# A change to a kernel

A Trainium2 kernel in raw Bass. Each change is traced through the code before it is run; then its result is given, and at the end why.

## The inputs

From the reference program:

~~~python
D_MODEL = 1024
BATCH = 1
SEQ = 256
DEPTH = 1
CHUNK = 64
Q_BLOCK = 128
A_HEADS = 8
A_HEAD_DIM = 64
A_WIDTH = A_HEADS * A_HEAD_DIM
IDX_HEADS = 8
IDX_DIM = 64
IDX_TOPK_MAX = 256
B_HEADS = 4
B_QK_DIM = 64
B_V_DIM = 128
B_QK_WIDTH = B_HEADS * B_QK_DIM
B_WIDTH = B_HEADS * B_V_DIM
MIX_WIDTH = A_WIDTH + B_WIDTH
IN_WIDTH = 3 * A_WIDTH + IDX_HEADS * IDX_DIM + IDX_DIM + IDX_HEADS + 2 * B_QK_WIDTH + 2 * B_WIDTH
REL_BUCKETS = 32
REL_MAX_DIST = 128
N_EXPERTS = 32
TOP_K = 4
D_FF = 1024
SWIGLU_LIMIT = 7.0
SWIGLU_ALPHA = 1.702
ROPE_BASE = 10000.0
RMS_EPS = 1e-5
LN_EPS = 1e-6
kernel_name = "hybrid_dsa_retention_moe_block"
_drawn_inputs = setup_inputs
def setup_inputs(seed: int = 0) -> dict:
    key = jax.random.key(seed)
    ks = jax.random.split(key, 16)
    f32 = jnp.float32
    def nrm(k, shape, scale):
        return jax.random.normal(k, shape, f32) * scale
    return {
        "x": nrm(ks[0], (BATCH, SEQ, D_MODEL), 1.0),
        "norm1_gain": 1.0 + nrm(ks[1], (DEPTH, D_MODEL), 0.02),
        "w_in": nrm(ks[2], (DEPTH, D_MODEL, IN_WIDTH), D_MODEL ** -0.5),
        "rel_bias": nrm(ks[3], (REL_BUCKETS, A_HEADS), 0.5),
        "idx_k_ln_gain": 1.0 + nrm(ks[4], (DEPTH, IDX_DIM), 0.02),
        "idx_k_ln_bias": nrm(ks[5], (DEPTH, IDX_DIM), 0.02),
        "ret_gn_gain": 1.0 + nrm(ks[6], (DEPTH, B_WIDTH), 0.02),
        "w_out": nrm(ks[7], (DEPTH, MIX_WIDTH, D_MODEL), MIX_WIDTH ** -0.5),
        "norm2_gain": 1.0 + nrm(ks[8], (DEPTH, D_MODEL), 0.02),
        "w_router": nrm(ks[9], (DEPTH, D_MODEL, N_EXPERTS), D_MODEL ** -0.5),
        "b_router": nrm(ks[10], (DEPTH, N_EXPERTS), 0.01),
        "w_mlp1": nrm(ks[11], (DEPTH, N_EXPERTS, D_MODEL, 2 * D_FF), D_MODEL ** -0.5),
        "b_mlp1": nrm(ks[12], (DEPTH, N_EXPERTS, 2 * D_FF), 0.01),
        "w_mlp2": nrm(ks[13], (DEPTH, N_EXPERTS, D_FF, D_MODEL), D_FF ** -0.5),
        "b_mlp2": nrm(ks[14], (DEPTH, N_EXPERTS, D_MODEL), 0.01),
        "final_gain": 1.0 + nrm(ks[15], (D_MODEL,), 0.02),
    }
def setup_inputs(seed=0):
    import zlib
    import numpy as np
    out = dict(_drawn_inputs(seed))
    spreads = {}
    factors = {'b_mlp1': 8.0, 'b_mlp2': 8.0, 'final_gain': 2.863}
    for name, (base, spread) in spreads.items():
        noise = np.random.default_rng([zlib.crc32(name.encode()), seed]).standard_normal(out[name].shape)
        drawn = base * np.exp(spread * noise) if base else spread * noise
        out[name] = jnp.asarray(drawn.astype(out[name].dtype))
    for name, factor in factors.items():
        out[name] = (out[name] * factor).astype(out[name].dtype)
    return out
~~~

## The kernel

This version passes the check below. Parts that the changes do not touch are left out, as marked.

~~~python
import numpy as np
import concourse.bass as bass
from concourse import mybir
from contextlib import ExitStack
F32 = mybir.dt.float32
BF16 = mybir.dt.bfloat16
I32 = mybir.dt.int32
ALU = mybir.AluOpType
ACT = mybir.ActivationFunctionType
AX = mybir.AxisListType
P = 128
D = 1024
S = 256
TT = S // P
KD = D // P
CH = 64
AH, DH = 8, 64
BH, BV = 4, 128
TOPK_KEYS = 64
NE, TOPK, FF = 32, 4, 1024
SLOTS = 64
# ... lines 22 to 28 left out
FAR = 1024.0
# ... lines 30 to 34 left out
def constants():
    ident = np.eye(P, dtype=np.float32)
# ... lines 37 to 46 left out
    before = (np.arange(P)[:, None] < np.arange(P)[None, :]).astype(np.float32)
    ones = np.ones((P, P), np.float32)
    slot = np.tile(np.arange(SLOTS, dtype=np.float32), (P, 1))
    pick = (np.arange(P)[:, None] % NE == np.arange(NE)[None, :]).astype(np.float32)
# ... lines 51 to 54 left out
def hybrid_block(nc, x, norm1_gain, w_in, rel_bias, idx_k_ln_gain, idx_k_ln_bias, ret_gn_gain, w_out,
# ... lines 56 to 58 left out
    with ctx:
        def sb(name, shape, dt=F32):
            return ctx.enter_context(nc.sbuf_tensor(name, shape, dt))
        def sem(name):
            return ctx.enter_context(nc.semaphore(name))
        w1r = sb("w1r", [P, 16, 2048])
        w2r = sb("w2r", [P, 4, 2048])
        acc = sb("acc", [P, TT, D])
        h2 = sb("h2", [P, TT, D])
        arena = sb("arena", [P, 5888])
        bias3 = sb("bias3", [96, 3072], BF16)
        small = sb("small", [P, 224])
        ident, slotn, pick = small[:, 0:128], small[:, 128:192], small[:, 192:224]
        sel_z = sb("sel_z", [96, 2, SLOTS], BF16)
# ... lines 73 to 80 stand in the diff
        one_ready = sem("one_ready"); zeros_ready = sem("zeros_ready")
        n_sweeps = sb("n_sweeps", [1, 1], I32)
        def carve(region, at, shape):
            n = int(np.prod(shape))
            v = region[:, at:at + n]
            if len(shape) == 2:
                v = v.rearrange("p (a b) -> p a b", a=shape[0])
            if len(shape) == 3:
                v = v.rearrange("p (a b c) -> p a b c", a=shape[0], b=shape[1])
            return v
        w2flat = w2r[:, :, :].rearrange("p a b -> p (a b)")
        low = w1r[:, 8:12, :].rearrange("p a b -> p (a b)")
        high = w1r[:, 12:16, :].rearrange("p a b -> p (a b)")
# ... lines 94 to 109 left out
        wout = carve(low, 0, [KD, D])
        qaT, kaT = carve(high, 0, [4, S]), carve(high, 1024, [4, S])
# ... lines 112 to 120 stand in the diff
        L = carve(arena, 2048, [AH, KW])
        bsrc = carve(arena, 2048, [3072])
        gain_rows, ln_rows = carve(arena, 1620, [P]), carve(arena, 1748, [P])
        kiT = carve(arena, 5120, [S])
        zeros = carve(arena, 5120, [S])
        kiw = carve(arena, 5376, [TT, 72])
        kin = carve(arena, 5520, [TT, P])
        x2T = carve(arena, 2048, [KD, S])
        lg, lw = carve(arena, 5120, [TT, 40]), carve(arena, 5200, [TT, 40])
# ... lines 130 to 136 stand in the diff
        hgT = carve(arena, 1280, [2, 4, P])
        glu, lin, sig = (carve(arena, 2304 + 512 * i, [512]) for i in range(3))
        ysb = carve(arena, 3840, [2, 512])
        gT = carve(arena, 4864, [2, S])
        actT = carve(arena, 5376, [4, P])
        fgb = w1r[:, 0, 0:1024]
# ... lines 143 to 149 stand in the diff
        bias_in = sem("bias_in"); bias_ready = sem("bias_ready"); bias_hi = sem("bias_hi"); bias_left = sem("bias_left"); bias_mid = sem("bias_mid"); pool_chain = sem("pool_chain")
        squared = sem("squared"); ms_ready = sem("ms_ready"); root_ready = sem("root_ready")
# ... lines 152 to 154 left out
        rank_first = sem("rank_first"); ranked = sem("ranked")
# ... lines 156 to 161 left out
        idx_mm = sem("idx_mm"); idx_relu = sem("idx_relu"); idx_added = sem("idx_added")
# ... lines 163 to 167 left out
        va_sb = sem("va_sb")
        log_mm = sem("log_mm"); log_sb = sem("log_sb"); nmax_ready = sem("nmax_ready")
        exp_done = sem("exp_done"); p_norm = sem("p_norm"); p_tr = sem("p_tr"); pT_act = sem("pT_act"); pT_dve = sem("pT_dve")
        pv_done = sem("pv_done"); mixA_sb = sem("mixA_sb")
        half_mm = sem("half_mm"); out_mm = sem("out_mm"); x2_ready = sem("x2_ready")
        h2_ready = sem("h2_ready"); x2_tr = sem("x2_tr"); x2T_act = sem("x2T_act"); x2T_dve = sem("x2T_dve"); wr_ready = sem("wr_ready"); route_mm = sem("route_mm")
        top_ready = sem("top_ready"); ex_done = sem("ex_done"); chosen_ready = sem("chosen_ready")
# ... lines 175 to 181 stand in the diff
        hg_sb = sem("hg_sb"); hg_tr = sem("hg_tr"); hgT_sb = sem("hgT_sb")
        z_read = sem("z_read"); glu_ready = sem("glu_ready");
# ... lines 184 to 192 left out
        w1_v = w_mlp1[0].rearrange("e (c p i a) f -> e c i p (a f)", c=2, p=P, i=2)
# ... lines 194 to 197 left out
        def _(sp):
            def load_win(c):
                if c >= 4:
                    sp.wait_ge(proj_done, c - 2)
                sp.dma_start(win[c % 4], win_v[:, :, CHUNK_COL[c]:CHUNK_COL[c] + 512]).then_inc(win_in[c % 4], 16)
            def load_w1(e, i, pair):
                sp.dma_start(w1r[:, 2 * pair:2 * pair + 2, :].rearrange("p a f -> p (a f)"), w1_v[e, i // 2, i % 2]).then_inc(w1_in[pair], 16)
            def load_w2(e, c):
                sp.dma_start(w2r[:, 2 * c:2 * c + 2, :].rearrange("p a f -> p (a f)"), w2_v[e, c]).then_inc(w2_in[c], 16)
            sp.dma_start(acc[:, 0, :], x_v[:, 0]).then_inc(x_in[0], 16)
            sp.dma_start(acc[:, 1, :], x_v[:, 1]).then_inc(x_in[1], 16)
            sp.dma_start(wki, win_v[:, :, 2048:2120]).then_inc(wki_in, 16)
            load_win(0)
            sp.dma_start(bsrc[0:32, 0:2048], b_mlp1[0]).then_inc(bias_in, 16)
            sp.dma_start(bsrc[0:32, 2048:3072], b_mlp2[0]).then_inc(bias_in, 16)
            load_win(1)
# ... lines 214 to 226 stand in the diff
            sp.wait_ge(L_ready, 4)
            sp.wait_ge(qkbT_tr, 2)
# ... lines 229 to 235 left out
            sp.dma_start(wout[:, 0:4], w_out[0].rearrange("(k p) n -> p k n", p=P)[:, 0:4]).then_inc(wout_in, 16)
            sp.wait_ge(log_mm, 4)
# ... lines 238 to 251 stand in the diff
                    load_w1(e, i, 4 * par + i)
            def next_w2(base, e):
# ... lines 254 to 284 left out
            sp.dma_start(fgb, final_gain.rearrange("(a d) -> a d", a=1).to_broadcast((P, D))).then_inc(fg_in, 16)
# ... lines 286 to 290 left out
        def _(pool):
            chain = [0]
            def link(ins):
                chain[0] += 1
                ins.then_inc(pool_chain, 1)
                pool.wait_ge(pool_chain, chain[0])
            for half in (slice(0, 64), slice(64, 128)):
                pool.dma_start(ln_rows[0:1, half], idx_k_ln_gain).then_inc(ln_in, 16)
# ... lines 299 to 304 stand in the diff
            raw = qkb.rearrange("p t (g n) -> p t g n", n=32)
            for dst, which in ((xcos, 0), (xsin, 1)):
                for tt in range(TT):
                    tab = rot[:, which, tt:tt + 1, :].to_broadcast((P, 16, 32))
# ... lines 309 to 313 left out
            nc.gpsimd.tensor_tensor(q4[:, :, 1, :], c4[:, :, 1, :], s4[:, :, 0, :], ALU.add).then_inc(rotated, 1)
            pool.wait_ge(relT_out, 16)
            pool.wait_ge(bias_ready, 1)
            t = rel_dram.tensor
            pool.dma_start(L[:, :, 0:P], bass.AP(t, S - 1, [[REL - 1, P], [P * REL, AH], [1, P]])).then_inc(relb_in, 16)
            pool.dma_start(L[:, :, P:KW], bass.AP(t, P - 1, [[REL - 1, P], [P * REL, AH], [1, S]])).then_inc(relb_in, 16)
# ... lines 320 to 326 left out
        def _(act):
# ... lines 328 to 330 left out
            act.dma_start(gain_rows[12:20, :], norm2_gain[0].rearrange("(k p) -> k p", p=P)).then_inc(gain_in, 16)
# ... lines 332 to 334 left out
            for t in range(TT):
# ... lines 336 to 338 left out
                nc.scalar.activation(square, acc[:, t, :], ACT.Square, accum_out=st[:, t:t + 1]).then_inc(squared, 1)
# ... lines 340 to 369 left out
            nc.scalar.activation(qbT, ps[:, 4, :].rearrange("p (h n) -> p h n", h=2), ACT.Copy).then_inc(qkbT_sb, 1)
            act.wait_ge(qkbT_tr, 2)
            nc.scalar.activation(kbT, ps[:, 5, :].rearrange("p (h n) -> p h n", h=2), ACT.Copy).then_inc(qkbT_sb, 1)
            act.wait_ge(row_mm, 1)
            nc.scalar.activation(rstd_row, ps[:, 6, 0:S], ACT.Copy).then_inc(row_sb, 1)
            act.wait_ge(bias_left, 1)
            nc.scalar.activation(bias3[32:64, :], bsrc[32:64, :], ACT.Copy).then_inc(bias_mid, 1)
            act.wait_ge(bias_left, 2)
            nc.scalar.activation(bias3[64:96, :], bsrc[64:96, :], ACT.Copy).then_inc(bias_ready, 1)
# ... lines 379 to 382 left out
            nc.scalar.activation(qaT[:, 2:4, :], ps[:, 3, :].rearrange("p (g n) -> p g n", g=2), ACT.Copy).then_inc(qa_act, 1)
# ... lines 384 to 391 left out
            def pT_out(h):
                act.wait_ge(p_tr, h + 1)
                if h >= 4:
                    act.wait_ge(pv_done, (h - 4) // 2 + 1)
                nc.scalar.activation(pT[:, h % 4, :], ps[:, 4 + h % 2, 0:KW], ACT.Copy).then_inc(pT_act, 1)
# ... lines 397 to 399 left out
            for t in range(TT):
                nc.scalar.activation(va[:, t, :], ps[:, 2 + t, :], ACT.Copy, scale=st[:, 6 + t:7 + t]).then_inc(va_sb, 1)
            for h in range(0, AH, 2):
                pT_out(h)
            nc.scalar.activation(spare[:, 0:1], spare[:, 1:2], ACT.Sqrt)
# ... lines 405 to 411 stand in the diff
                    act.wait_ge(squared, 2 + 2 * t + c)
                nc.scalar.activation(x2n[:, 0:512], acc[:, t, 512 * c:512 * c + 512], ACT.Square,
                                     accum_out=st[:, 100 + 2 * t + c:101 + 2 * t + c]).then_inc(squared, 1)
            def root2(t):
                act.wait_ge(first_half, t + 1)
# ... lines 417 to 441 stand in the diff
                    act.wait_ge(act_ready, base + e)
                nc.scalar.activation(sig, glu, ACT.Sigmoid, scale=1.702).then_inc(sig_ready, 1)
            def take_act(base, e):
                act.wait_ge(act_tr, base + e + 1)
                nc.scalar.activation(actT, ps[:, 7, :].rearrange("p (c n) -> p c n", c=4), ACT.Copy).then_inc(actT_sb, 1)
            def take_y(base, e, par):
# ... lines 448 to 451 left out
                nc.scalar.activation(ysb[hi:hi + 64, 1, :], ps[hi:hi + 64, 5, :], ACT.Copy).then_inc(y_sb, 1)
            def take_gT(half_base, m):
                act.wait_ge(gT_tr, half_base + m + 1)
                nc.scalar.activation(gT, ps[:, 6, :].rearrange("p (a n) -> p a n", a=2), ACT.Copy).then_inc(gT_sb, 1)
            def step(base, hb, m, par, first=False, last=False):
                e = 2 * m + par
# ... lines 458 to 464 stand in the diff
                    take_gT(hb, m)
                if last and par == 1:
# ... lines 467 to 474 stand in the diff
                    step(base, hb, m, 0)
                    step(base, hb, m, 1)
                m = NE // 2 - 1
                step(base, hb, m, 0)
# ... lines 479 to 485 stand in the diff
                with act.Fori(1, n) as r:
                    sweep(act.snap(r * NE), act.snap(r * (NE // 2)))
# ... lines 488 to 495 left out
        def _(dve):
            v = nc.vector
            chain = [0]
            def link(ins):
                chain[0] += 1
                ins.then_inc(dve_chain, 1)
                dve.wait_ge(dve_chain, chain[0])
# ... lines 503 to 506 left out
            v.tensor_copy(cols[:, 0:20], ps[:, 2, 384:404]).then_inc(cols_sb, 1)
            dve.wait_ge(cols_sb, 1)
            for g in range(4):
                t, k = g // 2, 4 * (g % 2)
                dve.wait_ge(xt_done, g + 1)
                v.tensor_tensor(hT[:, k:k + 4, P * t:P * t + P], ps[:, 4 + g, :].rearrange("p (k n) -> p k n", k=4),
                                cols[:, k:k + 4].rearrange("p (k a) -> p k a", a=1).to_broadcast((P, 4, P)),
                                ALU.mult).then_inc(hT_ready, 1)
# ... lines 515 to 528 left out
            v.tensor_scalar(st[:, 26:28], mv[:, :, 1], LN_EPS, None, ALU.add).then_inc(ms_ready, 1)
            dve.wait_ge(root_ready, 2)
            link(v.reciprocal(st[:, 30:32], st[:, 28:30]))
            for t in range(TT):
                v.tensor_scalar(kin[:, t, :].rearrange("p (a n) -> p a n", a=2),
                                kiw[:, t, 0:64].rearrange("p (a n) -> p a n", a=1).to_broadcast((P, 2, 64)),
                                mv[:, t, 0:1], st[:, 30 + t:31 + t], ALU.subtract, ALU.mult).then_inc(kin_ready, 1)
            for t in range(TT):
# ... lines 537 to 542 stand in the diff
            v.tensor_scalar(kiT, ps[:, 4, 0:S], cols[:, LNG:LNG + 1], cols[:, LNB:LNB + 1], ALU.mult, ALU.add).then_inc(kiT_sb, 1)
            for h in range(AH):
# ... lines 545 to 552 left out
                ins.then_inc(idx_added, 1)
                dve.wait_ge(idx_added, h + 1)
# ... lines 555 to 568 left out
            v.tensor_scalar(left[:, 0:P], left[:, 0:P], -3.2e38, MASKED, ALU.is_gt, ALU.mult).then_inc(mask_ready, 1)
            v.tensor_scalar(left[:, P:KW], left[:, P:KW], -3.2e38, MASKED, ALU.is_gt, ALU.mult).then_inc(mask_ready, 1)
            dve.wait_ge(bias_hi, 1)
# ... lines 572 to 580 stand in the diff
                link(v.reciprocal(gb[:, t, :], gb[:, t, :]))
                v.scalar_tensor_tensor(gb[:, t, :], ps[:, t, :], st[:, 6 + t:7 + t], gb[:, t, :], ALU.mult, ALU.mult).then_inc(g_silu, 1)
            dve.wait_ge(dec_in, 16)
            for h in range(BH):
                dve.wait_ge(ret_s, h // 2 + 1)
                v.tensor_tensor(sT[:, h, :], ps[:, 4 + h, 0:KW], dec[:, h, :], ALU.mult).then_inc(sT_sb, 1)
# ... lines 587 to 595 left out
            v.tensor_scalar(st[:, 80:88], gm[:, :, 1], LN_EPS, None, ALU.add).then_inc(ms_ready, 1)
            dve.wait_ge(root_ready, 3)
            link(v.reciprocal(st[:, 80:88], st[:, 88:96]))
            for t in range(TT):
# ... lines 600 to 604 left out
                v.tensor_tensor(yb[:, t, :], yb[:, t, :], gb[:, t, :], ALU.mult).then_inc(yb_ready, 1)
            dve.wait_ge(proj_done, 7)
            dve.wait_ge(row_sb, 1)
            for b in range(2):
                v.tensor_tensor(kaT[:, 2 * b:2 * b + 2, :], ps[:, b, :].rearrange("p (g n) -> p g n", g=2),
                                rstd_row.rearrange("p (a n) -> p a n", a=1).to_broadcast((P, 2, S)), ALU.mult).then_inc(ka_sb, 1)
            for b in range(2):
                dve.wait_ge(ob_tr, b + 1)
                v.tensor_tensor(mixT[:, 4 + 2 * b:6 + 2 * b, :], ps[:, 6 + b, :].rearrange("p (k n) -> p k n", k=2),
                                cols[:, GN + 2 * b:GN + 2 * b + 2].rearrange("p (k a) -> p k a", a=1).to_broadcast((P, 2, S)),
                                ALU.mult).then_inc(mixB_sb, 1)
            for h in range(AH):
# ... lines 617 to 619 left out
                v.scalar_tensor_tensor(L[:, h, P:KW], ps[:, 4 + h % 4, P:KW], st[:, 99:100], L[:, h, P:KW], ALU.mult, ALU.add).then_inc(log_sb, 1)
# ... lines 621 to 623 left out
                v.tensor_scalar(st[:, 16 + 2 * h:18 + 2 * h], st[:, 16 + 2 * h:18 + 2 * h], -1.0, None, ALU.mult).then_inc(nmax_ready, 1)
            for h in range(AH):
# ... lines 626 to 628 left out
                v.tensor_scalar(L[:, h, P:KW], L[:, h, P:KW], st[:, 49 + 2 * h:50 + 2 * h], None, ALU.mult).then_inc(p_norm, 1)
            def pT_out(h):
                dve.wait_ge(p_tr, h + 1)
# ... lines 632 to 640 left out
            def residual(t, c):
                dve.wait_ge(out_mm, 2 * t + c + 1)
                sl = acc[:, t, 512 * c:512 * c + 512]
                v.tensor_tensor(sl, ps[:, 2 * t + c, :], sl, ALU.add).then_inc(x2_ready, 1)
            def half2(t):
                dve.wait_ge(squared, 3 + 2 * t)
                v.tensor_scalar(st[:, 104 + t:105 + t], st[:, 100 + 2 * t:101 + 2 * t], 1.0 / D, RMS_EPS, ALU.mult, ALU.add).then_inc(first_half, 1)
# ... lines 648 to 665 stand in the diff
                v.tensor_scalar(chosen[:, t, :], lw[:, t, 0:NE], -3.2e38, None, ALU.is_lt).then_inc(chosen_ready, 1)
# ... lines 667 to 692 stand in the diff
            choose(1)
            place(1, rank_mm, 1)
            def gates():
                for t in range(TT):
                    dve.wait_ge(ex_done, t + 1)
                    link(v.reciprocal(st[:, 20 + t:21 + t], st[:, 10 + t:11 + t]))
# ... lines 699 to 719 stand in the diff
                for t in range(TT):
                    for which in range(2):
                        at = 64 * (par ^ which)
# ... lines 723 to 729 left out
            def swiglu(base, e, zb, free=True):
# ... lines 731 to 736 left out
                v.tensor_scalar(l3, z[:, :, :, 1], 7.0, -7.0, ALU.min, ALU.max).then_inc(z_read, 1)
                dve.wait_ge(z_read, base + e + 1)
                v.scalar_tensor_tensor(lin, lin, 1.0, glu, ALU.add, ALU.mult).then_inc(prod_ready, 1)
                dve.wait_ge(prod_ready, base + e + 1)
                dve.wait_ge(sig_ready, base + e + 1)
                v.tensor_tensor(lin, lin, sig, ALU.mult).then_inc(act_ready, 1)
# ... lines 743 to 749 left out
            def step(base, hb, m, par, first=False, last=False):
                e = 2 * m + par
                if not (last and par == 1):
                    one_hot(base, e + 1, 1 - par, free=not (first and par == 0))
                if not (first and par == 0):
# ... lines 755 to 760 stand in the diff
                    if par == 1:
                        gated_one_hot(base, hb, e + 1, m + 1, 0)
# ... lines 763 to 774 stand in the diff
                    step(base, hb, m, 1)
                m = NE // 2 - 1
                step(base, hb, m, 0)
                step(base, hb, m, 1, last=True)
                swiglu(base, NE - 1, 2)
                add_back(hb, NE // 2 - 1, 0)
                add_back(hb, NE // 2 - 1, 1, bank=0)
# ... lines 782 to 784 left out
            with dve.If(n > 1):
                with dve.Fori(1, n) as r:
                    v.tensor_scalar(rank[:, :, :], rank[:, :, :], -float(SLOTS), None, ALU.add).then_inc(shifted, 1)
# ... lines 788 to 791 left out
            for t in range(TT):
                dve.wait_ge(fin_sq, t + 1)
                v.tensor_scalar(st[:, 2 + t:3 + t], st[:, t:t + 1], 1.0 / D, RMS_EPS, ALU.mult, ALU.add).then_inc(fin_ms, 1)
                dve.wait_ge(fin_root, t + 1)
                link(v.reciprocal(st[:, 6 + t:7 + t], st[:, 4 + t:5 + t]))
                v.scalar_tensor_tensor(res[:, t, :], acc[:, t, :], st[:, 6 + t:7 + t], fgb, ALU.mult, ALU.mult).then_inc(res_ready, 1)
        @block.tensor
        def _(pe):
            mm = nc.tensor.matmul
# ... lines 801 to 872 left out
            for which in range(2):
                for g in range(2):
                    for t in range(TT):
                        at = 256 * which + 128 * g
# ... lines 877 to 883 stand in the diff
            pe.wait_ge(qkbT_sb, 2)
            pe.wait_ge(row_sb, 1)
# ... lines 886 to 925 left out
            for t in range(TT):
                for k in range(KD):
                    ins = mm(ps[:, 2 + t, :], hT[:, k, P * t:P * t + P], win[C_VA % 4][:, k, :], start=(k == 0), stop=(k == KD - 1))
                    if k % 4 == 1:
# ... lines 930 to 937 stand in the diff
            ins.then_inc(half_mm, 1)
            def values(g):
# ... lines 940 to 950 left out
            for g in range(4):
                for h in (2 * g, 2 * g + 1):
                    pe.wait_ge(p_norm, h + 1)
                    pe.wait_ge(log_sb, AH)
# ... lines 955 to 958 left out
                    ins.then_inc(p_tr, 1)
# ... lines 960 to 963 left out
            def project(t, c, ks=range(4)):
                for k in ks:
                    ins = mm(ps[:, 2 * t + c, :], mixT[:, k, P * t:P * t + P], wout[:, k, 512 * c:512 * c + 512], start=False, stop=(k == 3))
                if k == 3:
# ... lines 968 to 975 stand in the diff
                    if k == 0:
# ... lines 977 to 991 stand in the diff
            project(1, 0)
            x2_T(0, 1)
            project(1, 1, range(0, 2))
            pe.wait_ge(wr_ready, 1)
            route(0)
# ... lines 997 to 1012 stand in the diff
                                 h2[:, t, :].rearrange("p (j c q) -> p c j q", j=4, c=2)[:, c],
# ... lines 1014 to 1030 stand in the diff
                for n in range(2):
                    for c in range(2):
                        at = 1024 * c + 512 * n
# ... lines 1034 to 1036 left out
            def act_T(base, e):
                pe.wait_ge(act_ready, base + e + 1)
                pe.wait_ge(hgT_sb, base + hgT_until(e))
# ... lines 1040 to 1044 left out
            def down(base, e, par, free=True, tail=False):
# ... lines 1046 to 1048 left out
                for c in range(2):
                    at = 64 * (par ^ c)
                    mm(ps[at:at + 64, 4 + c, :], sel_y[:, par, :], bias3[:, 2048 + 512 * c:2560 + 512 * c], start=True, stop=False)
                for k in range(8):
                    if k % 4 == 0:
                        pe.wait_ge(w2_in[k // 4], 16 * base + 16 * (e + 1))
                    for c in range(2):
                        at = 64 * (par ^ c)
# ... lines 1057 to 1064 left out
            def scatter(base, hb, j, t, bank=4):
# ... lines 1066 to 1070 left out
                for c in range(2):
                    ins = mm(ps[:, bank + c, :], gT[:, c, P * t:P * t + P], ysb[:, c, :], start=True, stop=True)
# ... lines 1073 to 1079 stand in the diff
                ins.then_inc(gT_tr, 1)
            def step(base, hb, m, par, first=False, last=False):
                e = 2 * m + par
# ... lines 1083 to 1091 stand in the diff
                    if par == 0 and not first:
                        pe.wait_ge(gT_sb, hb + m)
                    gather(base, e + 1, 1 - par)
                z_rows(base, lap, 2, par)
                if par == 1 and not first:
                    scatter(base, hb, m - 1, 0)
                z_rows(base, lap, 3, par)
                if not tail:
                    gather_T(base, e + 1)
                z_rows(base, lap, 4, par)
                if par == 1 and not first:
                    scatter(base, hb, m - 1, 1)
                z_rows(base, lap, 5, par)
                if not head:
                    act_T(base, e - 1)
                z_rows(base, lap, 6, par)
                if par == 1:
                    gates_T(base, hb, m)
                z_rows(base, lap, 7, par)
                if not head:
                    if par == 1 and not first:
                        pe.wait_ge(added[1], hb + m)
                    down(base, e - 1, 1 - par, free=not (first and par == 1), tail=tail)
# ... lines 1115 to 1125 stand in the diff
                    step(base, hb, m, 0)
                    step(base, hb, m, 1)
                m = NE // 2 - 1
                step(base, hb, m, 0)
                step(base, hb, m, 1, last=True)
                down(base, NE - 1, 1)
                scatter(base, hb, NE // 2 - 1, 0)
                scatter(base, hb, NE // 2 - 1, 1, bank=0)
# ... lines 1134 to 1155 left out
~~~

## The check

Each version is built for the chip and then run in the instruction-level simulator with its race detector on. The run must end, and the outputs must be finite and agree with the reference within bounds. A version can fail by a data race, a semaphore race, a deadlock, NaN or inf, wrong values, a read of memory that it has not written, or a refusal by the build. The simulator fills memory that was never written with NaN and refuses most reads of bytes that still belong to an earlier tile.

## Change 1, to the kernel above

~~~diff
--- before.py
+++ after.py
@@ -73,8 +73,8 @@
         sel_y = sb("sel_y", [96, 2, SLOTS], BF16)
         rank = sb("rank", [P, TT, NE])
         gate = sb("gate", [P, TT, NE])
-        cols = sb("cols", [P, 22])
-        G1, GN, G2, LNG, LNB = 0, 8, 12, 20, 21
+        cols = sb("cols", [P, 30])
+        G1, GN, G2, LNG, LNB, GQ = 0, 8, 12, 20, 21, 22
         br = sb("br", [P, NE])
         st = sb("st", [P, 112])
         spare = sb("spare", [P, 3])
@@ -112,9 +112,6 @@
         rstd_row = carve(high, 2048, [S])
         pT = carve(high, 4096, [4, KW])
         va = carve(high, 5632, [TT, 512])
-        g2b = carve(high, 6656, [D])
-        before, ones = carve(high, 7680, [P]), carve(high, 7808, [P])
-        wr = carve(high, 7936, [KD, NE])
         mixT = carve(arena, 0, [KD, S])
         wki = carve(arena, 0, [KD, 72])
         relT, onehot, relb = carve(arena, 576, [REL]), carve(arena, 1088, [REL]), carve(arena, 1600, [AH])
@@ -130,7 +127,10 @@
         largest = carve(arena, 5432, [TT, 8])
         chosen, ex = carve(arena, 5280, [TT, NE]), carve(arena, 5344, [TT, NE])
         top8, top4 = carve(arena, 5408, [TT, 8]), carve(arena, 5424, [TT, TOPK])
-        x2n = carve(arena, 4096, [1024])
+        x2n = carve(arena, 4096, [512])
+        wr = carve(arena, 4608, [KD, NE])
+        before, ones = carve(arena, 5456, [P]), carve(arena, 5584, [P])
+        gain_q = carve(arena, 5780, [2, 4])
         onehotP = carve(arena, 0, [2, TT, SLOTS])
         gated = carve(arena, 256, [TT, 2, 128])
         hg = carve(arena, 768, [512])
@@ -143,7 +143,7 @@
         res = w1r[:, 1:2, :].rearrange("p a (t d) -> p (a t) d", t=TT)
         ps = ctx.enter_context(nc.psum_tensor("ps", [P, 8, 512], F32))
         x_in = [sem(f"x_in{t}") for t in range(TT)]; cols_sb = sem("cols_sb"); small_in = sem("small_in"); rel_in = sem("rel_in"); gain_in = sem("gain_in"); ln_in = sem("ln_in"); rot_in = sem("rot_in")
-        wki_in = sem("wki_in"); dec_in = sem("dec_in"); late_in = sem("late_in")
+        wki_in = sem("wki_in"); dec_in = sem("dec_in"); br_in = sem("br_in"); gq_in = sem("gq_in"); gq_sb = sem("gq_sb"); rank_in = sem("rank_in"); wr_in = sem("wr_in"); sel_first = sem("sel_first")
         win_in = [sem(f"win_in{i}") for i in range(4)]
         wout_in = sem("wout_in")
         relT_out = sem("relT_out"); relb_in = sem("relb_in")
@@ -175,7 +175,6 @@
         rank_mm = sem("rank_mm"); count_mm = sem("count_mm"); sweeps_ready = sem("sweeps_ready")
         dve_chain = sem("dve_chain")
         w1_in = [sem(f"w1_in{i}") for i in range(8)]
-        w1_first = sem("w1_first")
         w2_in = [sem(f"w2_in{i}") for i in range(2)]
         w1_used = sem("w1_used"); w2_used = sem("w2_used")
         p_ready = sem("p_ready"); gated_ready = sem("gated_ready"); gathered = sem("gathered")
@@ -214,13 +213,12 @@
             load_win(2)
             sp.dma_start(dec, c_dec.rearrange("p (h n) -> p h n", h=BH)).then_inc(dec_in, 16)
             load_win(3)
-            sp.dma_start(before, c_rank[:, 0:P]).then_inc(late_in, 16)
-            sp.dma_start(ones, c_rank[:, P:2 * P]).then_inc(late_in, 16)
-            sp.dma_start(wr, w_router[0].rearrange("(k p) e -> p k e", p=P)).then_inc(late_in, 16)
-            sp.dma_start(g2b, norm2_gain.to_broadcast((P, D))).then_inc(late_in, 16)
-            sp.dma_start(br[:, :], b_router.to_broadcast((P, NE))).then_inc(late_in, 16)
-            for c in range(4, 7):
-                load_win(c)
+            load_win(4)
+            sp.wait_ge(idx_added, AH)
+            sp.dma_start(before, c_rank[:, 0:P]).then_inc(rank_in, 16)
+            sp.dma_start(ones, c_rank[:, P:2 * P]).then_inc(rank_in, 16)
+            load_win(5)
+            load_win(6)
             for i, done in ((3, 5), (0, 6)):
                 sp.wait_ge(proj_done, done)
                 load_w1(0, i, i)
@@ -238,14 +236,14 @@
             load_w1(1, 2, 6)
             sp.wait_ge(proj_done, 8)
             load_w1(0, 2, 2)
+            sp.wait_ge(half_mm, 1)
+            load_w1(1, 1, 5)
+            sp.wait_ge(p_tr, AH)
+            sp.dma_start(wr, w_router[0].rearrange("(k p) e -> p k e", p=P)).then_inc(wr_in, 16)
             sp.wait_ge(pv_done, 4)
-            sp.dma_start(w1r[:, 14, :], w1_v[1, 1, 1, :, 0:2048]).then_inc(w1_first, 16)
+            load_w1(1, 3, 7)
             sp.wait_ge(out_mm, 4)
             load_w1(1, 0, 4)
-            load_w1(1, 1, 5)
-            sp.wait_ge(count_mm, 1)
-            sp.wait_ge(h2_ready, 4)
-            sp.dma_start(w1r[:, 15, :], w1_v[1, 1, 1, :, 2048:4096]).then_inc(w1_in[7], 16)
             def next_w1(base, e, par, pairs=range(4)):
                 for i in pairs:
                     sp.wait_ge(w1_used, 8 * base + (8 * (e - 2) + 2 * i + 2))
@@ -299,6 +297,8 @@
                 pool.dma_start(ln_rows[1:2, half], idx_k_ln_bias).then_inc(ln_in, 16)
             pool.dma_start(onehot[0:32, :], c_onehot).then_inc(rel_in, 16)
             pool.dma_start(relb[0:32, :], rel_bias).then_inc(rel_in, 16)
+            pool.dma_start(br[:, :], b_router.to_broadcast((P, NE))).then_inc(br_in, 16)
+            pool.dma_start(gain_q, norm2_gain[0].rearrange("(c q j) -> q c j", c=2, q=P)).then_inc(gq_in, 16)
             pool.dma_start(rot, c_rot.rearrange("p (a t n) -> p a t n", a=2, t=TT)).then_inc(rot_in, 16)
             pool.wait_ge(qkb_sb, 2)
             pool.wait_ge(rot_in, 16)
@@ -405,7 +405,7 @@
             def x2T_out(t):
                 act.wait_ge(x2_tr, 2 * t + 1)
                 nc.scalar.activation(x2T[:, 0:4, P * t:P * t + P],
-                                     ps[:, 4 + 2 * t, :].rearrange("p (k n) -> p k n", k=4), ACT.Copy).then_inc(x2T_act, 1)
+                                     ps[:, 4, :].rearrange("p (k n) -> p k n", k=4), ACT.Copy).then_inc(x2T_act, 1)
             def square_half(t, c):
                 act.wait_ge(x2_ready, 2 * t + c + 1)
                 if t or c:
@@ -417,25 +417,30 @@
                 act.wait_ge(squared, 4 + 2 * t)
                 nc.scalar.activation(st[:, 4 + t:5 + t], st[:, 101 + 2 * t:102 + 2 * t], ACT.Sqrt, scale=1.0 / D,
                                      bias=st[:, 104 + t:105 + t]).then_inc(root_ready, 1)
+            def copy_half(t, c):
+                nc.scalar.activation(h2[:, t, :].rearrange("p (j c q) -> p c j q", j=4, c=2)[:, c],
+                                     acc[:, t, 512 * c:512 * c + 512].rearrange("p (q j) -> p j q", j=4), ACT.Copy).then_inc(h2_ready, 1)
             square_half(0, 0)
             square_half(0, 1)
             root2(0)
             x2T_out(0)
+            copy_half(0, 0)
+            copy_half(0, 1)
             square_half(1, 0)
             x2T_out(1)
             square_half(1, 1)
             root2(1)
+            copy_half(1, 0)
+            copy_half(1, 1)
             for t in range(TT):
                 act.wait_ge(top_ready, t + 1)
                 nc.scalar.activation(top4[:, t, :], top8[:, t, 0:TOPK], ACT.Exp, bias=st[:, 8 + t:9 + t],
                                      accum_out=st[:, 10 + t:11 + t])
                 nc.scalar.activation(ex[:, t, :], lg[:, t, 0:NE], ACT.Exp, bias=st[:, 8 + t:9 + t]).then_inc(ex_done, 1)
             nc.scalar.activation(spare[:, 0:1], spare[:, 1:2], ACT.Sigmoid)
-            def take_hg(base, e, par):
-                act.wait_ge(gathered, base + e + 1)
+            def take_hg(base, e):
+                act.wait_ge(gathered, base + e)
                 nc.scalar.activation(hg, ps[:, 6, :], ACT.Copy).then_inc(hg_sb, 1)
-                act.wait_ge(hg_tr, base + e + 1)
-                nc.scalar.activation(hgT[:, par], ps[:, 7, :].rearrange("p (c n) -> p c n", c=4), ACT.Copy).then_inc(hgT_sb, 1)
             def sigmoid(base, e):
                 act.wait_ge(glu_ready, base + e + 1)
                 if not (isinstance(e, int) and e == 0 and isinstance(base, int)):
@@ -458,7 +463,7 @@
                 if not (first and par == 0):
                     sigmoid(base, e - 1)
                 if not (last and par == 1):
-                    take_hg(base, e + 1, 1 - par)
+                    take_hg(base, e + 1)
                 if not (first and par == 0):
                     take_act(base, e - 1)
                 if par == 1:
@@ -467,8 +472,9 @@
                     sigmoid(base, e)
                 if not (first and par == 0):
                     take_y(base, e - 1, 1 - par)
-            def sweep(base, hb):
-                take_hg(base, 0, 0)
+            def sweep(base, hb, start=False):
+                if not start:
+                    take_hg(base, 0)
                 step(base, hb, 0, 0, first=True)
                 step(base, hb, 0, 1, first=True)
                 with act.Fori(1, NE // 2 - 1) as m:
@@ -479,7 +485,7 @@
                 step(base, hb, m, 1, last=True)
                 take_act(base, NE - 1)
                 take_y(base, NE - 1, 1)
-            sweep(0, 0)
+            sweep(0, 0, start=True)
             act.wait_ge(sweeps_ready, 1)
             n = act.value_load(n_sweeps[0:1, 0:1], min_val=1, max_val=SWEEPS)
             with act.If(n > 1):
@@ -537,6 +543,8 @@
                 link(v.tensor_scalar(kiw[:, t, 64:72], kiw[:, t, 64:72], st[:, 6 + t:7 + t], IDX_SCALE, ALU.mult, ALU.mult))
             dve.wait_ge(relT_mm, 1)
             link(v.tensor_copy(cols[:, 20:22], ps[:, 5, 400:402]))
+            dve.wait_ge(gq_in, 16)
+            v.tensor_copy(cols[:, GQ:GQ + 8].rearrange("p (j c) -> p j c", j=4), gain_q.rearrange("p c j -> p j c")).then_inc(gq_sb, 1)
             dve.wait_ge(proj_done, 2)
             v.tensor_copy(qiT[:, 0:2, :], ps[:, 2, :].rearrange("p (g n) -> p g n", g=2)).then_inc(qi_dve, 1)
             dve.wait_ge(kiT_tr, 1)
@@ -572,9 +580,9 @@
             v.tensor_tensor(bsrc[32:64, :], bsrc[0:32, :], bias3[0:32, :], ALU.subtract).then_inc(bias_left, 1)
             dve.wait_ge(bias_mid, 1)
             v.tensor_tensor(bsrc[64:96, :], bsrc[32:64, :], bias3[32:64, :], ALU.subtract).then_inc(bias_left, 1)
-            dve.wait_ge(late_in, 80)
-            v.tensor_tensor(wr, wr, cols[:, G2:G2 + KD].rearrange("p (k a) -> p k a", a=1).to_broadcast((P, KD, NE)),
-                            ALU.mult).then_inc(wr_ready, 1)
+            for e in range(2):
+                ins = v.tensor_scalar(sel_z[:, e, :], pick[0:96, e:e + 1].to_broadcast((96, SLOTS)), 1.0, None, ALU.mult)
+            ins.then_inc(sel_first, 1)
             for t in range(TT):
                 dve.wait_ge(g_exp, t + 1)
                 link(v.tensor_scalar(gb[:, t, :], gb[:, t, :], 1.0, None, ALU.add))
@@ -648,18 +656,13 @@
             def norm2(t):
                 dve.wait_ge(root_ready, 4 + t)
                 v.reciprocal(st[:, 6 + t:7 + t], st[:, 4 + t:5 + t]).then_inc(norm2_ready, 1)
-            def scaled(t, c):
-                dve.wait_ge(x2_ready, 2 * t + c + 1)
-                v.tensor_tensor(h2[:, t, :].rearrange("p (j c q) -> p c j q", j=4, c=2)[:, c],
-                                acc[:, t, 512 * c:512 * c + 512].rearrange("p (q j) -> p j q", j=4),
-                                g2b[:, 512 * c:512 * c + 512].rearrange("p (q j) -> p j q", j=4), ALU.mult).then_inc(h2_ready, 1)
             def x2T_out(t):
                 dve.wait_ge(x2_tr, 2 * t + 2)
-                v.tensor_copy(x2T[:, 4:8, P * t:P * t + P], ps[:, 5 + 2 * t, :].rearrange("p (k n) -> p k n", k=4)).then_inc(x2T_dve, 1)
+                v.tensor_copy(x2T[:, 4:8, P * t:P * t + P], ps[:, 5, :].rearrange("p (k n) -> p k n", k=4)).then_inc(x2T_dve, 1)
             def choose(t):
                 dve.wait_ge(route_mm, t + 1)
                 dve.wait_ge(norm2_ready, t + 1)
-                link(v.scalar_tensor_tensor(lg[:, t, 0:NE], ps[:, t, 0:NE], st[:, 6 + t:7 + t], br[:, :], ALU.mult, ALU.add))
+                link(v.scalar_tensor_tensor(lg[:, t, 0:NE], ps[:, 6, NE * t:NE * t + NE], st[:, 6 + t:7 + t], br[:, :], ALU.mult, ALU.add))
                 link(v.max(top8[:, t, :], lg[:, t, 0:NE]))
                 link(v.tensor_copy(largest[:, t, 0:TOPK], top8[:, t, 0:TOPK]))
                 link(v.match_replace(lw[:, t, :], largest[:, t, :], lg[:, t, :], TAKEN))
@@ -667,26 +670,26 @@
                 v.tensor_scalar(st[:, 8 + t:9 + t], top8[:, t, 0:1], -1.0, None, ALU.mult).then_inc(top_ready, 1)
             def place(t, mm_done, count):
                 dve.wait_ge(mm_done, count)
-                link(v.scalar_tensor_tensor(rank[:, t, :], ps[:, 2, NE * t:NE * t + NE], FAR, chosen[:, t, :], ALU.add, ALU.mult))
+                link(v.scalar_tensor_tensor(rank[:, t, :], ps[:, 6, 64 + NE * t:64 + NE * t + NE], FAR, chosen[:, t, :], ALU.add, ALU.mult))
                 link(v.tensor_scalar(rank[:, t, :], rank[:, t, :], -FAR, None, ALU.add))
                 v.tensor_scalar(onehotP[:, 0, t, :], slotn, rank[:, t, 0:1], st[:, 6 + t:7 + t],
                                 ALU.is_equal, ALU.mult).then_inc(first_pick, 1)
+            dve.wait_ge(wr_in, 16)
+            v.tensor_tensor(wr, wr, cols[:, G2:G2 + KD].rearrange("p (k a) -> p k a", a=1).to_broadcast((P, KD, NE)),
+                            ALU.mult).then_inc(wr_ready, 1)
             dve.wait_ge(proj_done, 8)
+            dve.wait_ge(br_in, 16)
             residual(0, 0)
-            scaled(0, 0)
             residual(0, 1)
             half2(0)
-            scaled(0, 1)
             link(v.memset(lg[:, :, NE:40], TAKEN))
             link(v.memset(largest[:, :, TOPK:8], TAKEN))
             norm2(0)
             residual(1, 0)
             x2T_out(0)
-            scaled(1, 0)
             half2(1)
             choose(0)
             residual(1, 1)
-            scaled(1, 1)
             place(0, rank_first, 1)
             x2T_out(1)
             norm2(1)
@@ -699,21 +702,26 @@
                     link(v.scalar_tensor_tensor(gate[:, t, :], ex[:, t, :], st[:, 20 + t:21 + t], chosen[:, t, :], ALU.mult, ALU.mult))
             def count_sweeps():
                 dve.wait_ge(count_mm, 1)
-                link(v.tensor_reduce(st[0:1, 76:77], ps[0:1, 3, 0:NE], AX.X, ALU.max))
+                link(v.tensor_reduce(st[0:1, 76:77], ps[0:1, 5, 0:NE], AX.X, ALU.max))
                 for i in range(1, SWEEPS):
                     link(v.tensor_scalar(st[0:1, 76 + i:77 + i], st[0:1, 76:77], float(SLOTS * i), None, ALU.is_gt))
                 link(v.tensor_reduce(st[0:1, 80:81], st[0:1, 77:76 + SWEEPS], AX.X, ALU.add))
                 v.tensor_scalar(n_sweeps[0:1, 0:1], st[0:1, 80:81], 1.0, None, ALU.add).then_inc(sweeps_ready, 1)
             def one_hot(base, e, par, free=True):
                 if free:
-                    dve.wait_ge(gathered, base + e - 1)
+                    dve.wait_ge(hg_tr, base + e - 1)
                     dve.wait_ge(w1_used, 8 * base + 8 * (e - 1))
-                ins = v.tensor_scalar(sel_z[:, par, :], pick[0:96, bass.ds(e, 1)].to_broadcast((96, SLOTS)), 1.0, None, ALU.mult)
-                if not isinstance(e, int) or e > 0 or not isinstance(base, int):
-                    for t in range(TT):
-                        ins = v.tensor_scalar(onehotP[:, par, t, :], slotn, rank[:, t, bass.ds(e, 1)], st[:, 6 + t:7 + t],
-                                              ALU.is_equal, ALU.mult)
+                if not (isinstance(e, int) and e == 1 and isinstance(base, int)):
+                    v.tensor_scalar(sel_z[:, par, :], pick[0:96, bass.ds(e, 1)].to_broadcast((96, SLOTS)), 1.0, None, ALU.mult)
+                for t in range(TT):
+                    ins = v.tensor_scalar(onehotP[:, par, t, :], slotn, rank[:, t, bass.ds(e, 1)], st[:, 6 + t:7 + t],
+                                          ALU.is_equal, ALU.mult)
                 ins.then_inc(p_ready, 1)
+            def take_hgT(base, e, par):
+                dve.wait_ge(hg_tr, base + e + 1)
+                v.tensor_tensor(hgT[:, par].rearrange("p j (c n) -> p (j c) n", c=2), ps[:, 7, :].rearrange("p (b n) -> p b n", b=8),
+                                cols[:, GQ:GQ + 8].rearrange("p (b a) -> p b a", a=1).to_broadcast((P, 8, SLOTS)),
+                                ALU.mult).then_inc(hgT_sb, 1)
             def gated_one_hot(base, hb, e, m, par, free=True):
                 if par == 0 and free:
                     dve.wait_ge(gT_tr, hb + m)
@@ -755,6 +763,9 @@
                     swiglu(base, e - 1, 2 * (1 - par), free=not (first and par == 1))
                 if par == 1 and not first:
                     add_back(hb, m - 1, 0)
+                if not (last and par == 1):
+                    take_hgT(base, e + 1, 1 - par)
+                if par == 1 and not first:
                     add_back(hb, m - 1, 1)
                 pick_y(base, e, par, free=not first)
                 if not (last and par == 1):
@@ -763,12 +774,16 @@
                     else:
                         gated_one_hot(base, hb, e + 1, m, 1)
             def sweep(base, hb, start=False):
-                one_hot(base, 0, 0, free=False)
                 if start:
                     gates()
+                    dve.wait_ge(gq_sb, 1)
+                else:
+                    one_hot(base, 0, 0, free=False)
+                take_hgT(base, 0, 0)
+                step(base, hb, 0, 0, first=True)
+                if start:
                     count_sweeps()
                 gated_one_hot(base, hb, 0, 0, 0, free=False)
-                step(base, hb, 0, 0, first=True)
                 step(base, hb, 0, 1, first=True)
                 with dve.Fori(1, NE // 2 - 1) as m:
                     step(base, hb, m, 0)
@@ -877,7 +892,7 @@
                         ins = nc.tensor.transpose(ps[:, 4 + which, S * g + P * t:S * g + P * t + P], qkb[:, t, at:at + 128], ident)
                 ins.then_inc(qkbT_tr, 1)
             pe.wait_ge(diag_ready, 1)
-            pe.wait_ge(late_in, 80)
+            pe.wait_ge(rank_in, 32)
             mm(ps[:, 6, 0:S], ones, diag.rearrange("p t n -> p (t n)"), start=True, stop=True).then_inc(row_mm, 1)
             pe.wait_ge(qkb_sb, 2)
             chunk(C_GB, 0, by_token)
@@ -930,8 +945,9 @@
                         logits(2 * t + k // 4)
             ins.then_inc(proj_done, 1)
             pe.wait_ge(wout_in, 32)
-            pe.wait_ge(va_sb, 2)
-            for t in range(TT):
+            for t in range(TT):
+                if t == 1:
+                    pe.wait_ge(va_sb, 2)
                 for c in range(2):
                     for k in range(4, 8):
                         ins = mm(ps[:, 2 * t + c, :], mixT[:, k, P * t:P * t + P], wout[:, k, 512 * c:512 * c + 512], start=(k == 4), stop=False)
@@ -968,8 +984,10 @@
                     ins.then_inc(out_mm, 1)
             def x2_T(t, g):
                 pe.wait_ge(x2_ready, 2 * t + g + 1)
+                if t:
+                    pe.wait_ge((x2T_act, x2T_dve)[g], 1)
                 for k in range(4):
-                    ins = nc.tensor.transpose(ps[:, 4 + 2 * t + g, P * k:P * k + P], acc[:, t, P * (4 * g + k):P * (4 * g + k) + P], ident)
+                    ins = nc.tensor.transpose(ps[:, 4 + g, P * k:P * k + P], acc[:, t, P * (4 * g + k):P * (4 * g + k) + P], ident)
                 ins.then_inc(x2_tr, 1)
             def route(t):
                 for k in range(KD):
@@ -977,15 +995,22 @@
                         pe.wait_ge(x2T_act, t + 1)
                     if k == 4:
                         pe.wait_ge(x2T_dve, t + 1)
-                    ins = mm(ps[:, t, 0:NE], x2T[:, k, P * t:P * t + P], wr[:, k, :], start=(k == 0), stop=(k == KD - 1))
+                    ins = mm(ps[:, 6, NE * t:NE * t + NE], x2T[:, k, P * t:P * t + P], wr[:, k, :], start=(k == 0), stop=(k == KD - 1))
                 ins.then_inc(route_mm, 1)
-            def gather_first(t):
+            def gather_first(t, blocks):
                 pe.wait_ge(first_pick, t + 1)
                 pe.wait_ge(h2_ready, 2 * t + 2)
-                for c in range(2):
-                    ins = mm(ps[64 * c:64 * c + 64, 6, :], onehotP[:, 0, t, :],
-                             h2[:, t, :].rearrange("p (j c q) -> p c j q", j=4, c=2)[:, c], start=(t == 0), stop=(t == TT - 1))
+                for b in blocks:
+                    ins = mm(ps[:, 7, SLOTS * b:SLOTS * b + SLOTS], h2[:, t, P * b:P * b + P], onehotP[:, 0, t, :],
+                             start=(t == 0), stop=(t == TT - 1))
                 return ins
+            def z_bias(base, e, par, free=True):
+                if free:
+                    pe.wait_ge(z_read, base + e - 1)
+                for n in range(2):
+                    for c in range(2):
+                        at = 1024 * c + 512 * n
+                        mm(ps[64 * c:64 * c + 64, 2 * par + n, :], sel_z[:, par, :], bias3[:, at:at + 512], start=True, stop=False)
             project(0, 0)
             project(0, 1)
             x2_T(0, 0)
@@ -997,16 +1022,23 @@
             project(1, 1, range(2, 4))
             x2_T(1, 0)
             pe.wait_ge(chosen_ready, 1)
-            mm(ps[:, 2, 0:NE], before, chosen[:, 0, :], start=True, stop=True).then_inc(rank_first, 1)
+            mm(ps[:, 6, 64:64 + NE], before, chosen[:, 0, :], start=True, stop=True).then_inc(rank_first, 1)
             x2_T(1, 1)
             route(1)
-            gather_first(0)
-            mm(ps[:, 2, NE:2 * NE], ones, chosen[:, 0, :], start=True, stop=False)
+            pe.wait_ge(bias_ready, 1)
+            pe.wait_ge(sel_first, 1)
+            z_bias(0, 0, 0, free=False)
+            gather_first(0, range(0, 2))
+            mm(ps[:, 6, 64 + NE:64 + 2 * NE], ones, chosen[:, 0, :], start=True, stop=False)
             pe.wait_ge(chosen_ready, 2)
-            mm(ps[:, 2, NE:2 * NE], before, chosen[:, 1, :], start=False, stop=True).then_inc(rank_mm, 1)
-            gather_first(1).then_inc(gathered, 1)
+            mm(ps[:, 6, 64 + NE:64 + 2 * NE], before, chosen[:, 1, :], start=False, stop=True).then_inc(rank_mm, 1)
+            gather_first(0, range(2, 8))
+            gather_first(1, range(8)).then_inc(hg_tr, 1)
+            mm(ps[:, 5, 0:NE], ones, chosen[:, 0, :], start=True, stop=False)
+            mm(ps[:, 5, 0:NE], ones, chosen[:, 1, :], start=False, stop=True).then_inc(count_mm, 1)
+            z_bias(0, 1, 1, free=False)
             def gather(base, e, par):
-                pe.wait_ge(p_ready, base + e + 1)
+                pe.wait_ge(p_ready, base + e)
                 for t in range(TT):
                     for c in range(2):
                         ins = mm(ps[64 * c:64 * c + 64, 6, :], onehotP[:, par, t, :],
@@ -1014,17 +1046,10 @@
                                  start=(t == 0), stop=(t == TT - 1))
                 ins.then_inc(gathered, 1)
             def gather_T(base, e):
-                pe.wait_ge(hg_sb, base + e + 1)
+                pe.wait_ge(hg_sb, base + e)
                 for j in range(4):
                     ins = nc.tensor.transpose(ps[:, 7, P * j:P * j + P], hg[:, P * j:P * j + P], ident)
                 ins.then_inc(hg_tr, 1)
-            def z_bias(base, e, par, free=True):
-                if free:
-                    pe.wait_ge(z_read, base + e - 1)
-                for n in range(2):
-                    for c in range(2):
-                        at = 1024 * c + 512 * n
-                        mm(ps[64 * c:64 * c + 64, 2 * par + n, :], sel_z[:, par, :], bias3[:, at:at + 512], start=True, stop=False)
             def z_rows(base, lap, k, par):
                 if k % 2 == 0:
                     pe.wait_ge(w1_in[4 * par + k // 2], 16 * lap)
@@ -1073,7 +1098,7 @@
                 ins.then_inc(scattered, 1)
             def gates_T(base, hb, j):
                 pe.wait_ge(gated_ready, base + 2 * j + 2)
-                pe.wait_ge(hg_sb, base + (NE if isinstance(j, int) and j == NE // 2 - 1 else 2 * j + 3))
+                pe.wait_ge(hg_sb, base + (NE - 1 if isinstance(j, int) and j == NE // 2 - 1 else 2 * j + 2))
                 for which in range(2):
                     for t in range(TT):
                         ins = nc.tensor.transpose(ps[:, 6, S * which + P * t:S * which + P * t + P], gated[:, t, which, :], ident)
@@ -1083,9 +1108,8 @@
                 lap = hb + m + 1
                 head, tail = first and par == 0, last and par == 1
                 pe.wait_ge(hgT_sb, base + e + 1)
-                if first and par == 1:
-                    pe.wait_ge(w1_first, 16)
-                z_bias(base, e, par, free=not first)
+                if not (first and isinstance(base, int)):
+                    z_bias(base, e, par, free=not first)
                 z_rows(base, lap, 0, par)
                 z_rows(base, lap, 1, par)
                 if not tail:
@@ -1115,11 +1139,7 @@
             def sweep(base, hb, start=False):
                 if not start:
                     gather(base, 0, 0)
-                if start:
-                    pe.wait_ge(p_ready, 1)
-                    mm(ps[:, 3, 0:NE], ones, chosen[:, 0, :], start=True, stop=False)
-                    mm(ps[:, 3, 0:NE], ones, chosen[:, 1, :], start=False, stop=True).then_inc(count_mm, 1)
-                gather_T(base, 0)
+                    gather_T(base, 0)
                 step(base, hb, 0, 0, first=True)
                 step(base, hb, 0, 1, first=True)
                 with pe.Fori(1, NE // 2 - 1) as m:
~~~

### Trace

1. Hunks in order.
- `cols` grows to 30 columns, with `GQ` = 22.
- `g2b` is removed. `wr` moves to arena 4608..4863, `before`/`ones` to 5456..5711, `gain_q` is new at 5780..5787, and `x2n` shrinks to 4096..4607.
- New semaphores: `br_in`, `gq_in`, `gq_sb`, `rank_in`, `wr_in`, `sel_first`. `late_in` and `w1_first` go.
- SP: `before`/`ones` load after `idx_added >= AH`. w1 pair 5 loads after `half_mm`, pair 7 whole after `pv_done >= 4`, `wr` after `p_tr >= AH`.
- Pool loads `br` and `gain_q`.
- ACT: `x2T_out` always reads bank 4. `copy_half` writes `h2`. `take_hg` waits one count lower and loses the `hgT` copy.
- DVE: fills `cols[:, GQ:]` and the early `sel_z`. `choose` and `place` read bank 6, counts come from bank 5. `take_hgT` is new and the sweep is reordered.
- PE: the `va_sb` wait only for t == 1. x2 transposes go to banks 4 and 5, route and rank to bank 6. `gather_first` writes bank 7 in 8 blocks. `z_bias` for experts 0 and 1 is hoisted, and gather counts drop by one.

2. Arena placement. `kin` covers 5520..5775 and `kiw` 5376..5519, so `before`/`ones` overlay both. The `kiw` weights feed the index sums, and `sp.wait_ge(idx_added, AH)` holds the load until the last sum. `kin` is transposed before `kiT`, which those sums need, so both are dead by then. `gain_q` at 5780 lies past `kin` (end 5776) and past `largest` (5432..5447). `wr` lies inside `L` (2048 + 8·384 = 5120, with KW = P + S). `sp.wait_ge(p_tr, AH)` follows the last transpose of `L`, which orders the load. `actT` (5376..5887) later overwrites `ones` and `gain_q`. The copy into `cols` comes early in DVE order, and the count matmuls precede `act_T` on PE.

3. w1 loads. Pair 5 is rows 10, 11, holding `wout[:, 4:8]`. These are read by the k = 4..7 matmuls that end in `half_mm`, and `sp.wait_ge(half_mm, 1)` covers them. Pair 7 is rows 14, 15, which are `high` 4096..8191, now only `pT` and `va`. Both are last read before `pv_done` reaches 4. `w1_in[7]` still gets 16 per lap.

4. The `va_sb` wait. For t = 0 the matmuls write banks 0, 1, while `va` is read out of banks 2, 3. For t = 1, banks 2, 3 are written behind `pe.wait_ge(va_sb, 2)`. The earlier readers of banks 0, 1 (`ka_sb`) are waited for in lines left out.

5. `copy_half`. `copy_half(0, 0)` and `(0, 1)` follow `square_half(0, 1)`, which waited `x2_ready >= 2`. The t = 1 pair follows `x2_ready >= 4`. ScalarE's queue is strict FIFO, so `h2_ready` counts 2 and 4 match `2 * t + 2`.

6. Banks 4 and 5. For t = 1, `x2_T` waits `x2T_act >= 1` or `x2T_dve >= 1` before overwriting. The count matmuls into bank 5 follow `route(1)`, which waited `x2T_dve >= 2`. `down(0)` rewrites bank 5 at step(0, 1), after `act_T(0)` waits `act_ready >= 1`. DVE raises that in its step(0, 1), after `count_sweeps()`, so the read is finished.

7. Bank 6: can PE write while DVE reads? The Trainium skill, "PSUM — Partial Sum Buffer", states that two engines in one bank and quadrant collide even on disjoint columns.
- `choose(0)` reads columns 0..31 after `route_mm >= 1`. The next PE write there, columns 64..95, waits `chosen_ready >= 1`, which is ordered.
- `place(0)` reads columns 64..95 after `rank_first >= 1`.
- PE then runs `x2_T(1, 1)`, waiting `x2_ready >= 4` from `residual(1, 1)`, which precedes `place(0)` and so does not cover it.
- `route(1)` at k = 0 waits only `x2T_act >= 2`, raised by ACT's `x2T_out(1)` on `x2_tr >= 3`, with no DVE dependency past `residual(1, 0)`. It writes columns 32..63 of bank 6.
- The wait `x2T_dve >= 2`, which would order `place(0)` first, comes only at k = 4. Matmuls k = 0..3 are therefore unordered with the `place(0)` read. Line 976 (the k == 0 wait) is printed in the diff and adds nothing.
- Before the change route wrote banks 0, 1 and rank bank 2. This is a new PSUM bank conflict.

8. Bank 6 again. `choose(1)` reads columns 32..63 after `route_mm >= 2`. PE, after `z_bias` and `gather_first(0, range(0, 2))` (waiting `first_pick >= 1`, `h2_ready >= 2`), issues `mm(ps[:, 6, 96:128], ones, chosen[:, 0, :], start=True)`. That matmul stands before `pe.wait_ge(chosen_ready, 2)`, so it is a second unordered write-against-read pair. Its accumulation group itself is sound: the following `start=False` matmul finds its bits set.

9. Hoisted `z_bias(0, 0, 0)` writes banks 0, 1, last read by `residual(0, ·)`, long ordered through `x2_ready`. `z_bias(0, 1, 1)` writes banks 2, 3 after `x2_ready >= 4` was waited. No later `start=True` touches banks 0..3 before `z_rows`.

10. Bank 7 accumulation. `gather_first(0, ·)` issues 8 matmuls, block b at columns 64b..64b+63, all 128 partitions, each with `start=True`. The same Trainium skill page says a first matmul clears the written bits of the whole 2 KiB bank on the quadrants it writes.
- After block 7, only columns 448..511 keep their bits.
- `gather_first(1, range(8))` runs with `start=False`. Blocks 0..6 find clear bits and overwrite, and block 7 adds.
- Expert 0's gathered activations lose every token of tile 0 in 7 of 8 feature blocks. About 16 tokens get a wrong expert-0 output, finite and certain on every schedule.
- The old form used disjoint partition halves, so the groups did not clear each other.

11. Gain layout. `h2` index j·256 + c·128 + q holds feature 512c + 4q + j. Block b = 2j + c, and `cols[q, GQ + 2j + c]` = gain[512c + 4q + j]. This agrees for the first gather. For later experts the transposed `hg` block j has columns c·64 + slot, again (j c), so the layouts match. `take_hgT` has one PSUM input and an SBUF broadcast, which is legal. The `gain_q` DMA has runs of 4 contiguous elements.

12. Counts. In sweep 0, `gathered`, `hg_sb` and `p_ready` now reach 31, since expert 0 is skipped. `gather(e)` waits `p_ready >= e`, and `one_hot(1)` gives 1. `hg_tr` still reaches 32 and `take_hgT(e)` waits e + 1. In sweep 1, `gather(32, 0)` waits 32, which `one_hot(32, 0)` supplies. `gates_T` with j = 15 waits 31, which is reached. In step(0, 1), `take_hgT(2)` precedes nothing that PE's `gather_T(2)` needs: `p_ready >= 2` came from `one_hot(2)` earlier in that step. `act_T` waits `hgT_sb` via `hgT_until`, which is left out. No cycle appears in the printed lines.

13. Weighing. The bank 6 pairs of steps 7 and 8 have no ordering path, and step 7's comes first in execution, during routing. They are unordered on every schedule, though on disjoint columns. The lost accumulation of step 10 is certain. A pass is very unlikely. The forecast is a PSUM bank race first.

Verdict before the run: it fails with a data race (chance of passing: 3 in 100).

### Result

The version failed with a data race.

~~~text
PsumBankConflict: PSUM bank conflict (core 0): PE WRITE(ps) and the earlier DVE READ(ps) both use PSUM bank 6, partitions 0-31, and nothing orders them: the earlier instruction is DVE instruction #216 and engine PE is only synchronized with DVE instructions through #215.
Prior Instruction I-1409 : DVE TensorScalarPtr wait:S[rank_first]>=1 out=[dt.float32@rank_set:[[64, 128], [1, 32]]] in=[dt.float32@ps_set+3136:[[4096, 128], [1, 32]], 1024, dt.float32@arena_set+5280:[[5888, 128], [1, 32]]] op0=AluOpType.add reverse0=False op1=AluOpType.mult reverse1=False apply_transpose=False is_tensor_scalar_addr=False is_scalar_tensor_tensor=True is_tensor_tensor_scan=False negate_second_output=False  update:S[dve_chain]++1
Current Instruction I-2483 :  PE Matmult wait:S[x2T_act]>=2 out=[dt.float32@ps_set+3104:[[4096, 128], [1, 32]]] in=[dt.float32@arena_set+4608:[[5888, 128], [1, 32]], dt.float32@arena_set+2176:[[5888, 128], [1, 128]]] start_tensor_calc=True stop_tensor_calc=False tile_size=(128, 128) tile_position=(0, 0) 
~~~

## Trying a fix

Step 7 holds: DVE #216 (I-1409) is the `place(0)` read at `ps_set+3136`, and PE I-2483 is `route(1)` writing `ps_set+3104`, waiting only `x2T_act` >= 2. Waiting `first_pick` >= 1 supplies the order. Steps 8 and 10 need an earlier `chosen_ready` wait and one bank-7 `start`.

~~~diff
--- before.py
+++ after.py
@@ -1003,5 +1003,5 @@
                 for b in blocks:
                     ins = mm(ps[:, 7, SLOTS * b:SLOTS * b + SLOTS], h2[:, t, P * b:P * b + P], onehotP[:, 0, t, :],
-                             start=(t == 0), stop=(t == TT - 1))
+                             start=(t == 0 and b == 0), stop=(t == TT - 1))
                 return ins
             def z_bias(base, e, par, free=True):
@@ -1025,4 +1025,5 @@
             mm(ps[:, 6, 64:64 + NE], before, chosen[:, 0, :], start=True, stop=True).then_inc(rank_first, 1)
             x2_T(1, 1)
+            pe.wait_ge(first_pick, 1)
             route(1)
             pe.wait_ge(bias_ready, 1)
@@ -1030,6 +1031,6 @@
             z_bias(0, 0, 0, free=False)
             gather_first(0, range(0, 2))
+            pe.wait_ge(chosen_ready, 2)
             mm(ps[:, 6, 64 + NE:64 + 2 * NE], ones, chosen[:, 0, :], start=True, stop=False)
-            pe.wait_ge(chosen_ready, 2)
             mm(ps[:, 6, 64 + NE:64 + 2 * NE], before, chosen[:, 1, :], start=False, stop=True).then_inc(rank_mm, 1)
             gather_first(0, range(2, 8))
~~~

`first_pick` follows the linked `place(0)` read, and `chosen_ready` >= 2 follows the `choose(1)` read, so both bank 6 pairs are ordered. Neither wait closes a cycle, because `rank_first` and `route_mm` come earlier on PE. Block 0 clears bank 7 once, so the other tile-0 blocks overwrite and tile 1 adds. Later counts agree, but `hgT_until` is left out and may hide another fault. Chance of passing: 82 in 100.

The patched version stopped with an error in the simulator.

~~~text
RuntimeError: I-2517: start=False matmul into ps outside an open accumulation group in that PSUM bank (none started, already stopped, or the data belongs to another group): missing start=True?
~~~

### A second try, on top of the first

The first fault, the unordered bank 6 pair, is gone, and `chosen_ready` was moved soundly. The bank 7 part fell short: `start=(t == 0 and b == 0)` fits the chip's written bits, but the simulator wants every accumulating matmul inside a group opened for its own data. I-2517 is likely `gather_first(0, range(0, 2))` at block 1, the first matmul there with t = 0 and `start=False`: block 0 opened only columns 0..63, and columns 64..127 had no group. Starting every block while the others stay open loses tile 0, as step 10 found. A repair has to finish one block before the next starts: `start` at t = 0, `stop` at t = 1, block outermost. A later `start` clears only bits, so finished sums keep their data. Both tiles must then be ready, so one call after `rank_mm` replaces three.

~~~diff
--- before.py
+++ after.py
@@ -998,10 +998,11 @@
                     ins = mm(ps[:, 6, NE * t:NE * t + NE], x2T[:, k, P * t:P * t + P], wr[:, k, :], start=(k == 0), stop=(k == KD - 1))
                 ins.then_inc(route_mm, 1)
-            def gather_first(t, blocks):
-                pe.wait_ge(first_pick, t + 1)
-                pe.wait_ge(h2_ready, 2 * t + 2)
-                for b in blocks:
-                    ins = mm(ps[:, 7, SLOTS * b:SLOTS * b + SLOTS], h2[:, t, P * b:P * b + P], onehotP[:, 0, t, :],
-                             start=(t == 0 and b == 0), stop=(t == TT - 1))
+            def gather_first():
+                pe.wait_ge(first_pick, TT)
+                pe.wait_ge(h2_ready, 2 * TT)
+                for b in range(8):
+                    for t in range(TT):
+                        ins = mm(ps[:, 7, SLOTS * b:SLOTS * b + SLOTS], h2[:, t, P * b:P * b + P], onehotP[:, 0, t, :],
+                                 start=(t == 0), stop=(t == TT - 1))
                 return ins
             def z_bias(base, e, par, free=True):
@@ -1030,10 +1031,8 @@
             pe.wait_ge(sel_first, 1)
             z_bias(0, 0, 0, free=False)
-            gather_first(0, range(0, 2))
             pe.wait_ge(chosen_ready, 2)
             mm(ps[:, 6, 64 + NE:64 + 2 * NE], ones, chosen[:, 0, :], start=True, stop=False)
             mm(ps[:, 6, 64 + NE:64 + 2 * NE], before, chosen[:, 1, :], start=False, stop=True).then_inc(rank_mm, 1)
-            gather_first(0, range(2, 8))
-            gather_first(1, range(8)).then_inc(hg_tr, 1)
+            gather_first().then_inc(hg_tr, 1)
             mm(ps[:, 5, 0:NE], ones, chosen[:, 0, :], start=True, stop=False)
             mm(ps[:, 5, 0:NE], ones, chosen[:, 1, :], start=False, stop=True).then_inc(count_mm, 1)
~~~

Each block's group now opens and closes in two adjacent matmuls, so nothing in bank 7 accumulates outside its group and both tiles are summed. `place(1)` needs only `rank_mm`, issued before the wait for `first_pick` >= 2, and `h2_ready` >= 4 comes from ACT without PE's later work, so no cycle appears. `hg_tr` still gets one increment. The hoisted `z_bias` groups stay open in banks 0 to 3 until `z_rows`, untouched between. The reordered sweep, with its left-out waits, remains the main risk. Chance of passing: 84 in 100.

The patched version passed the check.

The run confirms that nothing the check tests still fails (not run on a chip). The patch cures the three faults; no hunk was tested alone. It gives up the early tile-0 gather, and `route(1)` waits for `place(0)`. The second cause misreads its message, which speaks of a group "in that PSUM bank". I-2517 is likely tile 1, block 1, after block 0's `stop` closed that group. "A repair has to finish one block" is not borne out: by the message's wording, holding `stop` back to the last block should do as well.

## Why change 1 failed

The rule is in the Trainium skill, "PSUM — Partial Sum Buffer": two engines in one bank and quadrant collide even on disjoint columns, with an error status and wrong reads, so a run on a chip would go wrong when the two overlap. Before the change `route` wrote banks 0 and 1 and the rank matmuls bank 2, so `route(1)` shared no bank with `place(0)`. The matmul with `ones` into bank 2 stood behind `gather_first(0)`, which waits `first_pick >= 1`.

The same page gives the rule for the gather: a matmul that sets `start` clears the written bits of the whole bank in its quadrants, and the next one without it overwrites there. The old gather put its two halves on partitions 0..63 and 64..127, in different quadrants. The simulator adds a rule of its own: as its message puts it, a matmul of this gather with `start=False` needs an open accumulation group in its bank, and here a `stop` closes it.

The trace in hindsight. Step 7 decided it, naming the reported pair and the late `x2T_dve` wait. One phrase there is false: "no DVE dependency past `residual(1, 0)`". `route(1)` follows `x2_T(1, 1)` on PE, which waits `x2_ready >= 4`, so PE is ordered through `residual(1, 1)`; the gap remains. Step 7 also misplaces a line: line 976, `if k == 0:`, is printed in the kernel listing, and the diff prints the wait on line 977. The faults of steps 8 and 10 were never reported by a run; the patched version has neither, since `chosen_ready >= 2` now comes before the matmul with `ones`, and each block of bank 7 sums both tiles before the next one starts. Step 2 took `KW = P + S` from use, not a printed definition. Steps 2, 3, 4 and 12 rested on left-out lines; the patched version keeps those parts, which settles them for the simulator only, and only on the paths that run took.

To carry over. When results are packed into disjoint columns of one PSUM bank, check that the first matmul of each new group is ordered after every earlier VectorE or ScalarE read or write of that bank in the quadrants it writes, and that its `start` and `stop` leave no other group there half summed. A wait placed midway through the accumulation loop does not order the matmuls before it.
